# A change to a kernel

A Trainium2 kernel in Tile. Each change is traced through the code before it is run; then its result is given, and at the end why.

## The inputs

From the reference program:

~~~python
D_MODEL = 1024
BATCH = 1
SEQ = 256
DEPTH = 1
D_POOL = D_MODEL // 2
POOL_WINDOWS = (2, 4, 8, 16)
N_POOL_GROUPS = len(POOL_WINDOWS)
POOL_GROUP_DIM = D_POOL // N_POOL_GROUPS
V_HEAD_DIM = 64
N_HEADS = (D_MODEL // 2) // V_HEAD_DIM
D_ATTN = N_HEADS * V_HEAD_DIM
D_MIX = D_POOL + D_ATTN
QK_NOPE_DIM = 64
QK_ROPE_DIM = 32
QK_DIM = QK_NOPE_DIM + QK_ROPE_DIM
Q_LORA_RANK = D_MODEL // 4
KV_LORA_RANK = D_MODEL // 8
ROPE_THETA = 10000.0
Q_BLOCK = 128
D_IN_PROJ = D_POOL + Q_LORA_RANK + KV_LORA_RANK + QK_ROPE_DIM
N_EXPERTS = 32
TOP_K = 4
D_EXPERT = D_MODEL
SWIGLU_ALPHA = 1.702
SWIGLU_LIMIT = 7.0
MOE_BLOCK = 128
RMS_EPS = 1e-6
HEAD_DIM = 64
N_HEADS_2 = D_MODEL // HEAD_DIM
ML_HEADS = N_HEADS_2 // 4
FOX_HEADS = (N_HEADS_2 - ML_HEADS) // 2
MOBA_HEADS = N_HEADS_2 - ML_HEADS - FOX_HEADS
FOX_W = FOX_HEADS * HEAD_DIM
ML_W = ML_HEADS * HEAD_DIM
MOBA_W = MOBA_HEADS * HEAD_DIM
ML_CHUNK = 64
ML_CONV = 4
MOBA_BLOCK = 256
MOBA_TOPK = 3
ALIBI_MAX = 8.0
def setup_inputs(seed=0):
    out = dict(first_inputs(seed))
    for name, value in second_inputs(seed + 1).items():
        if name != "x":
            out[name + "_2"] = value
    return out
def setup_inputs(seed=0):
    import zlib
    import numpy as np
    out = dict(_drawn_inputs(seed))
    spreads = {}
    factors = {'b_gate_up': 8.0,
     'b_down': 8.0,
     'b_ada_2': 5.238,
     'norm1_g_2': 8.0,
     'norm2_g_2': 8.0,
     'fox_f_bias_2': 8.0,
     'fox_q_g_2': 8.0,
     'fox_k_g_2': 8.0,
     'ml_conv_b_2': 64.0,
     'ml_i_bias_2': 64.0,
     'ml_f_bias_2': 8.0,
     'ml_h_g_2': 53.041,
     'moba_q_g_2': 8.0,
     'moba_k_g_2': 8.0}
    for name, (base, spread) in spreads.items():
        noise = np.random.default_rng([zlib.crc32(name.encode()), seed]).standard_normal(out[name].shape)
        drawn = base * np.exp(spread * noise) if base else spread * noise
        out[name] = __import__('jax').numpy.asarray(drawn.astype(out[name].dtype))
    for name, factor in factors.items():
        out[name] = (out[name] * factor).astype(out[name].dtype)
    return out
~~~

## The kernel

This version passes the check below. Parts that the changes do not touch are left out, as marked.

~~~python
import math
from contextlib import contextmanager
import numpy as np
import concourse.bass as bass
import concourse.tile as tile
from concourse import mybir
from concourse._compat import with_exitstack
F32 = mybir.dt.float32
F32R = mybir.dt.float32r
BF = mybir.dt.bfloat16
I32 = mybir.dt.int32
U32 = mybir.dt.uint32
AF = mybir.ActivationFunctionType
OP = mybir.AluOpType
AX = mybir.AxisListType
PSUM = bass.MemoryType.PSUM
P = 128
T = 256
NT = 2
D = 1024
KD = 8
E = 32
CAP = 64
GRP = 4
OVF = 20
NH = 8
FOX, ML, MOBA = 6, 4, 6
FF = 2816
EPS = 1e-6
NEG = -1.0e30
MAGIC = 12582912.0
TWO_PI = 2.0 * math.pi
RING_W = 2048
KEPT = (0, 1, 2, 3, 4, 5, 8)
SPL = (6, 7, 12)
BIG = (10, 11)
YAT = 9
EXTRA = (16, 17, 18, 19, 20, 21) + BIG + (14, 15)
VECS = (("g_attn_norm", 8), ("g_q_a", 2), ("g_kv_a", 1), ("g_out_pool", 4), ("g_out_attn", 4), ("g_ffn_norm", 8),
        ("norm1_g_2", 8), ("norm2_g_2", 8), ("ml_conv_w_2", 16), ("ml_conv_b_2", 4), ("c_2", 8), ("ml_h_g_2", 2),
        ("b_ada_2", 48), ("fox_q_g_2", 1), ("fox_k_g_2", 1), ("moba_q_g_2", 1), ("moba_k_g_2", 1),
        ("g_final", 8), ("pool_scale", 4), ("b_pool", 4))
ROWS = ("b_router", "fox_f_bias_2", "ml_i_bias_2", "ml_f_bias_2")
COLS = {}
NVEC = 0
for _n, _c in VECS:
    COLS[_n] = NVEC
    NVEC += _c
def pack(inputs):
    arrays = {k: np.ascontiguousarray(v) for k, v in inputs.items()}
    cols = []
    for name, n in VECS:
        v = arrays.pop(name).reshape(-1)
        if v.size == 64:
            v = np.concatenate([v, v])
        cols.append(v.reshape(n, P).T)
    rows = np.concatenate([arrays.pop(name).reshape(1, -1) for name in ROWS], axis=1)
    cols.append(np.repeat(rows, P, axis=0))
    cols.append(np.ascontiguousarray(arrays.pop("positions").reshape(NT, P).T).view(np.float32))
    arrays["vecs"] = np.ascontiguousarray(np.concatenate(cols, axis=1))
    arrays["w_router"] = np.ascontiguousarray(arrays["w_router"].reshape(KD, P, E).transpose(1, 0, 2))
    bias = arrays["b_gate_up"].reshape(E, 2, 2, 512).transpose(2, 0, 1, 3)
    arrays["bias"] = np.ascontiguousarray(np.repeat(bias[:, None], 2, axis=1).reshape(P, 2, 512))
    def block(name, k, nk, o, n):
        w = arrays[name]
        w = w.reshape(-1, P, w.shape[-1])
        return w[k:k + nk, :, o:o + n].transpose(1, 0, 2)
    moe = np.empty((E, 6, P, 2 * RING_W), np.float32)
    wg, wd = arrays["w_gate_up"].reshape(E, 4, 2, P, 2 * D), arrays["w_down"].reshape(E, 2, 4, P, D)
    moe[:, :4] = wg.transpose(0, 1, 3, 2, 4).reshape(E, 4, P, 4 * D)
    moe[:, 4:] = wd.transpose(0, 1, 3, 2, 4).reshape(E, 2, P, 4 * D)
    rest = [block(*src).reshape(-1) for _, src in specs() if len(src) == 5 and src[0] != "moe"]
    for name in {src[0] for _, src in specs() if len(src) == 5 and src[0] != "moe"} | {"w_gate_up", "w_down"}:
        arrays.pop(name, None)
    arrays["moe"] = moe
    arrays["rest"] = np.concatenate(rest)
    return arrays
def specs():
    out = []
    def add(key, *src):
        out.append((key, src))
    for k, n in W_R:
        add(("w_r", k), "w_in", k, n, 512, 416)
    for k in range(0, KD, 4):
        add(("w_u", k), "w_in", k, 4, 0, 512)
    add("w_q_b", "w_q_b", 0, 2, 0, 768)
    add("w_kv_b", "w_kv_b", 0, 1, 0, 1024)
    nada = [0]
    def ada(n):
        for i in range(nada[0], nada[0] + n):
            o, m, k, j = ADA[i]
            add(("ada", i), "w_ada_2", k, j, o, m)
        nada[0] += n
    for g in HEAD:
        if g == "pool":
            add("w_pool", "w_pool", 0, 4, 0, P)
        elif g == "ada":
            ada(1)
        elif g < 2:
            add(("w_op", g), "w_out", 0, 4, g * 512, 512)
        else:
            add(("w_out", g), "w_out", g, 2, 0, 1024)
    def dn(e):
        n = 2 if e == E - 1 else 4
        for k in range(0, KD, n):
            add(("dn", e, k), "moe", e, 4 + k // 4, k % 4, n)
    for e in range(E):
        for k in range(0, KD, 2):
            add(("gu", e, k), "moe", e, k // 2, 0, 2)
            if (e, k) == BD_AT:
                add(("bd",), "b_down")
        if e and e != OVF + 1:
            dn(e - 1)
        if e in (OVF, E - 1):
            dn(e)
    off = {"fq": (0, 384), "fk": (384, 384), "fv": (768, 390), "mqk": (1158, 512), "mv": (1670, 256),
           "mo": (1926, 264), "bq": (2190, 384), "bk": (2574, 384), "bv": (2958, 384)}
    for g in PROJ:
        if isinstance(g, int):
            ada(g)
            continue
        h = int(g[-1])
        add((g[:-1], h), "w_in_2", 4 * h, 4, *off[g[:-1]])
    for k in range(0, KD, 2):
        add(("wo2", k), "w_out_2", k, 2, 0, 1024)
    ada(4)
    for b in range(FF // 256):
        add(("fg", b), "w_gate_up_2", 0, KD, b * 256, 256)
        add(("fu", b), "w_gate_up_2", 0, KD, FF + b * 256, 256)
        add(("fd", b), "w_down_2", 2 * b, 2, 0, 1024)
    return out
RS = -1.0 / 8192
PROJ = ('fv0', 3, 'fv1', 'mo0', 1, 'mo1', 1, 'fq0', 1, 'fq1', 'fk0', 'fk1', 1, 'mqk0', 1, 2, 'mqk1', 'mv0', 1, 'mv1',
        'bq0', 1, 'bq1', 'bk0', 'bk1', 'bv0', 'bv1')
ADA = [(0, 2048, k, 1) for k in range(8)] + [(2048, 2048, k, 1) for k in range(8)] + [
    (4096, 1024, k, 2) for k in range(0, 8, 2)] + [(5120, 1024, k, 2) for k in range(0, 8, 2)]
HEAD = ('ada', 'ada', 'ada', 'pool', 'ada', 'ada', 'ada', 'ada', 'ada', 0, 1, 4, 6)
W_R = ((0, 2), (2, 2), (4, 4))
WARM = (14, 24)
BD_AT = (9, 6)
MODE = "ddddpppp" "pppppppp" "ddpp" "pppp"
GRPS = (0, 8, 16, 20, 24)
STEPS = (3, 2, 0, 0)
ASTEP = 2
QSTEP = (0, 1)
ADAT = (10, 11, 13, 15, 15, 15, 16, 17, 18, 20, 20, 20, 20)
F1 = 2
HT = 3
W1 = (2, 0, 1, 1, 1, 1, 0, 0, 0)
W2 = (1, 1, 1, 1, 1, 1, 2, 2, 1, 1, 2, 1)
W3 = (2, 1, 2, 0, 1, 2, 2, 1, 2)
LAST = ('gu', 31, 4)
SCAT_AT, TURN_AT = 1, 5
class Net:
    def __init__(self, ctx, tc, a, out):
        self.tc, self.nc, self.a, self.out = tc, tc.nc, a, out
        self.const = ctx.enter_context(tc.tile_pool(name="const", bufs=1))
        self.ringp = ctx.enter_context(tc.tile_pool(name="ring", bufs=1))
        self.uid = 0
        self.space = [None] * 7
        self.phase(F32, 0, 1, 2, 3, 4)
        self.phase(F32R, 5)
        self.slots, self.held_by = sorted(KEPT + SPL + (YAT,)), {}
        self.kept = set(KEPT)
        self.turn = {"s": 0, "b": 0, "c": 0}
        self.ps = ctx.enter_context(tc.tile_pool(name="ps", bufs=4, space=PSUM))
        self.loads, self.tiles = [], {}
        self.issued = 0
    @contextmanager
    def ordered(self, *engines):
        bb = self.nc.cur_bb.bb
        n = len(bb.instructions)
        yield
        last = {}
        info = mybir.DependencyInfo(mybir.DependencyClass.NoSync, mybir.DependencyReason.DATA)
        for i in bb.instructions[n:]:
            if i.engine in engines:
                if i.engine in last:
                    self.tc.add_manual_dep(i, last[i.engine], info, reason="ordered")
                last[i.engine] = i.name
    def nm(self, s):
        self.uid += 1
        return f"{s}_{self.uid}"
    def tl(self, pool, shape, tag, bufs=1, dt=F32):
        return pool.tile(shape, dt, name=self.nm(tag), tag=tag, bufs=bufs)
    def acc(self):
        return self.ps.tile([P, 512], F32, name=self.nm("acc"), tag="acc", bufs=4)
    def tr(self):
        return self.ps.tile([P, 512], F32, name=self.nm("tr"), tag="tr", bufs=4)
    def plan(self, key, src, shape):
        self.loads.append((key, src, shape))
    def pick(self, n):
        free = [g for g in self.slots if self.issued < self.last or g in self.kept]
        if n == 1:
            return free[:1]
        for i, g in enumerate(free):
            if g ^ 1 in free[:i]:
                return [g & ~1, g | 1]
        return []
    def granule(self, g, n=1):
        return self.space[g // 2][:, g % 2 * RING_W:(g % 2 + n) * RING_W]
    def pump(self, upto=None):
        while self.issued < (upto or len(self.loads)):
            key, src, shape = self.loads[self.issued]
            n = 1
            for s in shape[1:]:
                n *= s
            got = self.pick(1 if n <= RING_W else 2)
            if not got:
                return
            for g in got:
                self.slots.remove(g)
            self.held_by[key] = got
            v = self.granule(got[0], len(got))[:shape[0], :n]
            if len(shape) == 3:
                v = v.rearrange("p (a b) -> p a b", a=shape[1])
            self.tc.keep_in_program_order(self.nc.sync.dma_start(v, src))
            self.tiles[key] = v
            self.issued += 1
    def phase(self, dt, *which):
        for i in which:
            self.space[i] = self.ringp.tile([P, RING_W * 2], dt, name=self.nm("ring"), tag=f"ring{i}", bufs=1)
    def next_of(self, tag, dt=F32R):
        i = self.turn[tag]
        self.turn[tag] = i + 1
        if tag == "c":
            return self.ringp.tile([P, RING_W], dt, name=self.nm("cols"), tag=f"cols{i % 2}", bufs=1)
        return self.granule((SPL if tag == "s" else BIG)[i % (3 if tag == "s" else 2)])
    def big(self, shape, dt, tag="b"):
        n = 1
        for d in shape[1:]:
            n *= d
        t = self.next_of(tag, dt)[:shape[0], :n]
        return t.rearrange("p (a b) -> p a b", a=shape[1])
    def deepen(self, ep):
        self.phase(F32, 5)
        self.slots.remove(12)
        self.space += [ep.tile([P, 2 * RING_W], F32, name=f"extra{i}") for i in range(4)]
        self.slots += EXTRA
        self.pump()
    def borrow(self, pool, dt):
        self.space[6] = pool.tile([P, RING_W], dt, name=self.nm("ring"))
    def chunk(self, key):
        return self.tiles[key]
    def release(self, key):
        self.slots += self.held_by.pop(key)
        self.pump()
    def table(self, i):
        nc = self.nc
        return nc.scalar.add_instruction(mybir.InstLoadActFuncSet(name=nc.get_next_instruction_name(),
                                                                  act_func_set_id=i, ins=[], outs=[]))
    def vcol(self, name, i=0, n=1):
        o = COLS[name] + i
        return self.vt[:, o:o + n]
    def mm(self, out, l, r, start, stop):
        self.nc.tensor.matmul(out, lhsT=l, rhs=r, start=start, stop=stop, skip_group_check=True)
    def mm3(self, out, l, r, start, stop):
        self.mm(out, l[0], r[0], start, False)
        self.mm(out, l[1], r[0], False, False)
        self.mm(out, l[0], r[1], False, stop)
    def pair(self, tag="s"):
        return self.next_of(tag)
# ... lines 263 to 276 left out
    def halves(self, w, t, pool=None):
        n = 1
        for d in w.shape[1:]:
            n *= d
        if pool is None:
            hi, lo = t[:, :n], t[:, RING_W // 2:RING_W // 2 + n]
        else:
            hi, lo = (self.tl(pool, [P, 1024], t, 3, F32R)[:, :n] for t in ("wh", "wl"))
        if len(w.shape) == 3:
            hi, lo = (t.rearrange("p (a b) -> p a b", a=w.shape[1]) for t in (hi, lo))
        return hi, lo
# ... lines 288 to 317 left out
    def meansq(self, dst, src, n, scratch):
        self.nc.scalar.activation(scratch, src, AF.Square, bias=0.0, scale=1.0 / math.sqrt(n), accum_out=dst)
    def warm(self, n):
        p = self.tr()
        for i in range(n):
            self.nc.tensor.transpose(p[:, :P], self.ident, self.ident)
    def rows_T(self, src, nk, k0, tt, hi, lo):
        nc = self.nc
        for g in range(0, nk, 4):
            p = self.tr()
            for j in range(4):
                nc.tensor.transpose(p[:, j * P:(j + 1) * P], src[:, (g + j) * P:(g + j + 1) * P], self.ident)
            t = p.rearrange("p (a b) -> p a b", a=4)
            dh, dl = (d[:, k0 + g:k0 + g + 4, tt * P:(tt + 1) * P] for d in (hi, lo))
            nc.scalar.copy(dh, t)
            nc.vector.tensor_tensor(dl, t, dh, op=OP.subtract)
    def plan_loads(self):
        a, at = self.a, 0
# ... lines 336 to 354 left out
    def constants(self):
        nc, a, c = self.nc, self.a, self.const
        self.eps = c.tile([P, 1], F32, name="eps")
        nc.vector.memset(self.eps, EPS)
        self.table(6)
        self.x = c.tile([P, NT, D], F32, name="x")
# ... lines 361 to 364 left out
        self.vt = c.tile([P, NVEC + 46 + NT], F32, name="vt")
# ... lines 366 to 368 left out
        self.ident = c.tile([P, P], F32, name="ident")
# ... lines 370 to 372 left out
    def constants2(self, hp):
        nc, a, c = self.nc, self.a, self.const
        self.dist = ji = c.tile([P, T], F32, name="ji")
# ... lines 376 to 378 left out
        self.tri = c.tile([P, P], F32, name="tri")
        nc.vector.tensor_scalar(self.tri, ji[:, :P], 0.0, None, op0=OP.is_ge)
        self.stri = c.tile([P, P], F32, name="stri")
        nc.vector.tensor_scalar(self.stri, ji[:, :P], 0.0, None, op0=OP.is_gt)
        self.ones = c.tile([P, P], F32, name="ones")
        nc.vector.memset(self.ones, 1.0)
        self.mask = c.tile([P, T], F32, name="mask")
# ... lines 386 to 388 left out
        self.iota_e = c.tile([P, E], F32, name="iota_e")
        nc.gpsimd.iota(self.iota_e, pattern=[[1, E]], base=0, channel_multiplier=0, allow_small_or_imprecise_dtypes=True)
        self.iota_c = c.tile([P, CAP], F32, name="iota_c")
# ... lines 392 to 394 left out
        self.bgu = c.tile([P, 2, 512], F32R, name="bgu")
        self.selb = c.tile([P, 2, E], F32, name="selb")
    def constants3(self):
        nc = self.nc
        nc.gpsimd.tensor_tensor(self.wrt, self.wrt, self.vcol("g_ffn_norm", 0, KD)[:, :, None].to_broadcast([P, KD, E]),
                                op=OP.mult)
        nc.gpsimd.memset(self.selb, 0.0)
        for q in range(4):
            r = slice(32 * q, 32 * q + 32)
            nc.gpsimd.tensor_copy(self.selb[r, q // 2, :], self.ident[r, r])
# ... lines 405 to 502 left out
    def head(self):
        nc, c = self.nc, self.const
        tl = self.tl
        with self.tc.tile_pool(name="hp", bufs=1, reuse_waits="tile") as hp:
# ... lines 507 to 514 left out
            ET = mybir.EngineType
# ... lines 516 to 530 left out
            H = lambda k, tt: (Hh[:, k, tt * P:(tt + 1) * P], Hl[:, k, tt * P:(tt + 1) * P])
# ... lines 532 to 611 left out
            def scores(h, p):
                self.mm(p[:, 0:P], qT[:, h, 0:P], kT[:, h, 0:P], True, True)
                self.mm(p[:, P:384], qT[:, h, P:T], kT[:, h, :], True, True)
            def finish(h, p, r):
                i = h // 2
                ya = tl(hp, [P, NT, P], "ya", 2)
                nc.vector.tensor_tensor(ya.rearrange("p t (h d) -> p t h d", h=2), p, r, op=OP.mult)
                late.append((i, ya))
            def flush():
                while late:
                    i, ya = late.pop()
                    q = self.tr()
                    for tt in range(NT):
                        nc.tensor.transpose(q[:, tt * P:(tt + 1) * P], ya[:, tt, :], self.ident)
                    nc.scalar.copy(Mh[:, 4 + i, :], q[:, :T])
                    nc.vector.tensor_tensor(Ml[:, 4 + i, :], q[:, :T], Mh[:, 4 + i, :], op=OP.subtract)
                    for tt in range(NT):
                        self.meansq(mq[:, tt, i:i + 1], ya[:, tt, :], 512, scr[:, tt * P:(tt + 1) * P])
            def wsplit(k, n):
                if k < 4:
                    return self.split(self.chunk(("w_op", n))[:, k:k + 2, :], hp, self.vcol("g_out_pool", k, 2))
                w = self.chunk(("w_out", k))[:, :, n * 512:(n + 1) * 512]
                return self.split(w, hp, self.vcol("g_out_attn", k - 4, 2))
            def wmm(p, w, k, tt, k0):
                for j in range(2):
                    l = (Mh[:, k + j, tt * P:(tt + 1) * P], Ml[:, k + j, tt * P:(tt + 1) * P])
                    self.mm3(p, l, (w[0][:, j], w[1][:, j]), k + j == k0, k + j == k0 + 3)
            def wadd(p, r, tt, n):
                d = self.x[:, tt, n * 512:(n + 1) * 512]
                nc.vector.scalar_tensor_tensor(d, p, r[:, tt:tt + 1], d, op0=OP.mult, op1=OP.add)
            def inv(ms, tag):
                r = self.rsqrt_act(hp, ms, tag, NT)
                nc.vector.tensor_scalar(r, r, -0.5, None, op0=OP.mult)
                return r
# ... lines 646 to 756 left out
    def ada_setup(self):
        nc, c = self.nc, self.const
        self.cs = c.tile([P, KD], F32, name="cs")
        v = self.vcol("c_2", 0, KD)
        nc.scalar.activation(self.cs, v, AF.Exp, bias=0.0, scale=-1.0)
        nc.vector.tensor_scalar(self.cs, self.cs, 1.0, None, op0=OP.add)
        nc.vector.reciprocal(self.cs, self.cs)
        nc.vector.tensor_tensor(self.cs, self.cs, v, op=OP.mult)
        self.mod = c.tile([P, 48], F32, name="mod")
        self.adan, self.aacc = 0, None
        self.mr = c.tile([P, 512], F32, name="mr")
# ... lines 768 to 807 left out
    def ada_to(self, n):
        self.ada_step(n - self.adan)
    def ada_finish(self, o, m):
        nc = self.nc
        n = m // 512
        p = self.tr()
        for i in range(4):
            nc.tensor.transpose(p[:, i * P:(i + 1) * P], self.mr[:, i * P:(i + 1) * P], self.ident)
        p = p.rearrange("p (i j x) -> p i j x", i=4, j=4)[:, :, :, 0]
        c = o // P
        d = self.mod[:, c:c + 4 * n].rearrange("p (j i) -> p i j", i=4)
        nc.vector.tensor_tensor(d, p[:, :, :n], self.vcol("b_ada_2", c, 4 * n).rearrange("p (j i) -> p i j", i=4), op=OP.add)
        if n < 4:
            nc.vector.tensor_tensor(d, p[:, :, n:], d, op=OP.add)
    def late_constants(self):
        nc, c = self.nc, self.const
        self.ada_finish(0, 2048)
        self.A1 = c.tile([P, KD], F32, name="A1")
        nc.vector.scalar_tensor_tensor(self.A1, self.mod[:, 8:16], 1.0, self.vcol("norm1_g_2", 0, KD), op0=OP.add,
                                       op1=OP.mult)
        self.qg = c.tile([P, 2], F32, name="qg")
        for i, n in enumerate(("fox", "moba")):
            nc.vector.scalar_tensor_tensor(self.qg[:, i:i + 1], self.vcol(n + "_q_g_2"), 0.125 * RS * RS,
                                           self.vcol(n + "_k_g_2"), op0=OP.mult, op1=OP.mult)
    def rowbc(self, dst, colsl, scale=1.0):
        nc = self.nc
        for n in range(2):
            p = self.tr()
            for j in range(4):
                k = n * 4 + j
                self.mm(p[:, j * P:(j + 1) * P], colsl[:, k:k + 1].to_broadcast([P, P]), self.ident, True, True)
            nc.scalar.activation(dst[:, n * 512:(n + 1) * 512], p, AF.Copy, scale=scale)
    def route_tiles(self, hp):
        tl = self.tl
        self.rt = [tl(self.const, [P, NT, n], t) for n, t in ((E, "lg"), (8, "v8"))]
        self.rt += [tl(hp, [P, NT, 8], "i8", 1, U32), tl(hp, [P, NT, 8], "if8")]
        self.hs = tl(hp, [P, NT, 2], "hs")
        self.hT = [tl(hp, [P, 4, T], "hT")]
        for t, n in (("msf", 1), ("raf", 1), ("rbf", 1), ("rao", NT), ("rbo", NT)):
            tl(hp, [P, n], t, 2)
    def route_setup(self, hp):
        c, tl = self.const, self.tl
        self.hh = self.big([P, NT, D], F32R, "c")
        self.hl = self.big([P, NT, D], F32R, "c")
        self.hT.append(tl(hp, [P, 1024], "wh", 3).rearrange("p (a b) -> p a b", a=4))
        self.lp = self.tr()
        self.G, self.rk, self.sel = (c.tile([P, NT, E], F32, name=n) for n in ("G", "rk", "sel"))
        self.rf = c.tile([P, NT], F32, name="rf")
# ... lines 856 to 869 left out
    def route_split(self, tt, n):
        nc = self.nc
        sl = slice(n * 512, (n + 1) * 512)
        x = self.x[:, tt, sl]
        hi = nc.scalar.copy(self.hh[:, tt, sl], x)
        lo = nc.vector.tensor_tensor(self.hl[:, tt, sl], x, self.hh[:, tt, sl], op=OP.subtract)
        if n:
            self.tc.keep_in_program_order(hi)
            self.tc.keep_in_program_order(lo)
# ... lines 879 to 904 left out
    def gate_values(self, mp):
        nc, sel = self.nc, self.sel
        lg, v8 = self.rt[:2]
        ex = self.tl(mp, [P, NT, E], "ex")
        nv = self.tl(mp, [P, NT], "nv")
        gs = self.tl(mp, [P, NT], "gs")
        keep = self.tc.keep_in_program_order
        keep(nc.vector.tensor_scalar(nv, v8[:, :, 0], -1.0, None, op0=OP.mult))
        for tt in range(NT):
            keep(nc.scalar.activation(ex[:, tt, :], lg[:, tt, :], AF.Exp, bias=nv[:, tt:tt + 1], scale=1.0))
        for tt in range(NT):
            keep(nc.vector.scalar_tensor_tensor(ex[:, tt, :], ex[:, tt, :], 1.0, sel[:, tt, :], op0=OP.mult, op1=OP.mult,
                                                accum_out=gs[:, tt:tt + 1]))
        nc.vector.reciprocal(gs, gs)
        for tt in range(NT):
            nc.vector.tensor_scalar(self.G[:, tt, :], ex[:, tt, :], gs[:, tt:tt + 1], None, op0=OP.mult)
    def counts(self, mp):
        nc = self.nc
        p = self.tr()
        for tt in range(NT):
            self.mm(p[:, 0:E], self.ones, self.sel[:, tt, :], tt == 0, tt == 1)
        cm = self.tl(mp, [P, 1], "cm")
        nc.vector.tensor_reduce(out=cm, in_=p[:, 0:E], axis=AX.X, op=OP.max)
        self.cmax = mp.tile([P, 1], I32, name="cmax")
        nc.vector.tensor_copy(self.cmax, cm)
        self.cnt = mp.tile([P, E], I32, name="cnt")
        nc.vector.tensor_copy(self.cnt, p[:, 0:E])
        self.Go = mp.tile([P, NT, E], F32, name="Go")
        nc.vector.scalar_tensor_tensor(self.Go, self.rk, float(CAP) + 0.5, self.G, op0=OP.is_gt, op1=OP.mult)
    def moe(self):
        nc, c, tl = self.nc, self.const, self.tl
        with self.tc.tile_pool(name="mp", bufs=1, reuse_waits="tile") as mp, \
                self.tc.tile_pool(name="ep", bufs=1, side="right", reuse_waits="tile") as ep:
            self.deepen(ep)
            xg, ST, pend = {}, {}, {}
            PM = {}
            acts, turned = {}, {}
            def select(g):
                e0 = g * GRP
                Pm = tl(mp, [P, NT, GRP, CAP], "Pm", 1, F32R)
                for tt in range(NT):
                    nc.vector.tensor_tensor(Pm[:, tt], self.rk[:, tt, e0:e0 + GRP][:, :, None].to_broadcast([P, GRP, CAP]),
                                            self.iota_c[:, None, :].to_broadcast([P, GRP, CAP]), op=OP.is_equal)
                PM[g] = Pm
            def scale(g):
                rg = tl(mp, [P, GRP * CAP], "rg")
                p = self.tr()
                for tt in range(NT):
                    self.mm(p[:, :256], self.rf[:, tt:tt + 1].to_broadcast([P, P]),
                            PM[g][:, tt].rearrange("p a b -> p (a b)").bitcast(F32), tt == 0, tt == 1)
                nc.scalar.copy(rg, p[:, :256])
                return rg
            def part(g, p, k, i):
                src = (self.hh, self.hl)[i]
                for j in range(2):
                    for tt in range(NT):
                        self.mm(p[:, j * 256:(j + 1) * 256], src[:, tt, (k + j) * P:(k + j + 1) * P],
                                PM[g][:, tt].rearrange("p a b -> p (a b)"), i + j + tt == 0, i == 1 and tt == 1)
            def evac(g, p, k, rg):
                x = tl(mp, [P, 2, GRP * CAP], "xg", 4)
                for j in range(2):
                    nc.vector.scalar_tensor_tensor(x[:, j, :], p[:, j * 256:(j + 1) * 256], self.vcol("g_ffn_norm", k + j), rg,
                                                   op0=OP.mult, op1=OP.mult)
                xg[g, k] = x
            def gather(g, rg, k):
                p = self.tr()
                part(g, p, k, 0)
                part(g, p, k, 1)
                evac(g, p, k, rg)
            def gather_first():
                select(0)
                self.route_split(1, 1)
                ps = [self.tr(), self.tr(), self.acc(), self.acc()]
                for k in range(0, KD, 2):
                    part(0, ps[k // 2], k, 0)
                rg = scale(0)
                for k in range(0, KD, 2):
                    part(0, ps[k // 2], k, 1)
                    evac(0, ps[k // 2], k, rg)
                self.gate_values(mp)
            def scat_T(g):
                s_ = tl(mp, [P, GRP, T], "ST", 1, F32R)
                for e in range(0, GRP, 2):
                    p = self.tr()
                    for j in range(2):
                        for tt in range(NT):
                            for s in range(2):
                                self.mm(p[64 * s:64 * s + 64, j * T + tt * P:j * T + (tt + 1) * P],
                                        PM[g][:, tt, e + j].bitcast(F32), self.ident, True, True)
                    nc.vector.tensor_copy(s_[:, e:e + 2, :], p.rearrange("p (a b) -> p a b", a=2))
                ST[g] = s_
            def gate_up(e, rg, hooks):
                g, i = divmod(e, GRP)
                pg, pu = self.acc(), self.acc()
                sb = tl(mp, [P, 2, CAP], "sb", 2, F32R)
                nc.gpsimd.tensor_copy(sb, self.selb[:, :, e:e + 1].to_broadcast([P, 2, CAP]))
                for h, d in enumerate((pg, pu)):
                    self.mm(d, sb.rearrange("p a b -> p (a b)"), self.bgu[:, h, :], True, False)
                for k in range(KD):
                    w = self.chunk(("gu", e, k - k % 2))[:, k % 2]
                    for d, o in ((pg, 0), (pu, 1024)):
                        for s in range(2):
                            nc.tensor.matmul(d[64 * s:64 * s + 64, :], lhsT=xg[g, k - k % 2][:, k % 2, i * CAP:(i + 1) * CAP],
                                             rhs=w[:, o + s * 512:o + (s + 1) * 512], start=False, stop=k == KD - 1,
                                             skip_group_check=True)
                    if k % 2:
                        self.release(("gu", e, k - 1))
                    if rg is not None and k % 2:
                        gather(g + 1, rg, k - 1)
                    if k in hooks:
                        hooks[k]()
                acts[e] = self.swiglu(mp, pg, pu)
            def turn(e):
                act = acts.pop(e)
                p = self.tr()
                for j in range(4):
                    nc.tensor.transpose(p[:, j * P:(j + 1) * P], act[:, j * P:(j + 1) * P], self.ident)
                aT = turned[e] = tl(mp, [P, 4, P], "aT", 1)
                nc.scalar.activation(aT.rearrange("p a b -> p (a b)"), p, AF.Copy, scale=0.5)
                if e == E - 1:
                    self.tc.keep_in_program_order(self.table(6))
            def down(e):
                aT = turned.pop(e)
                pd = self.tr()
                n = 2 if e == E - 1 else 4
                for k in range(KD):
                    w = self.chunk(("dn", e, k - k % n))
                    for s in range(2):
                        nc.tensor.matmul(pd[64 * s:64 * s + 64, :], lhsT=aT[:, k % 4, (k // 4) * 64:(k // 4) * 64 + 64],
                                         rhs=w[:, k % n, s * 512:(s + 1) * 512], start=k == 0, stop=k == KD - 1,
                                         skip_group_check=True)
                    if k % n == n - 1 and (e, k) != (OVF, KD - 1):
                        self.release(("dn", e, k + 1 - n))
                yh, yl = tl(mp, [P, 512], "gc", 1, F32R), tl(mp, [P, 512], "uc", 1, F32R)
                i = nc.scalar.copy(yh, pd)
                j = nc.vector.tensor_tensor(yl, pd, yh, op=OP.subtract)
                if e == E - 1:
                    keep = self.tc.keep_in_program_order
                    keep(i)
                    keep(j)
                    self.phase(F32R, 3, 5)
                    w = self.chunk(("fv", 0))
                    self.pre = [(w[:, 2 * q:2 * q + 2, :], *self.halves(w[:, 2 * q:2 * q + 2, :], self.pair("bs"[q])))
                                for q in range(2)]
                    for w, hi, lo in self.pre:
                        keep(nc.scalar.copy(hi, w))
                pend[e] = yh, yl
            def scatter(e):
                g, i = divmod(e, GRP)
                ys = pend.pop(e)
                for tt in range(NT):
                    for s in range(2):
                        p = self.tr()
                        for j in range(2):
                            ins = nc.tensor.matmul(p, lhsT=ST[g][64 * s:64 * s + 64, i, tt * P:(tt + 1) * P],
                                                   rhs=ys[j][64 * s:64 * s + 64, :], start=j == 0, stop=j == 1)
                            self.tc.keep_in_program_order(ins)
                        d = self.x[:, tt, s * 512:(s + 1) * 512]
                        ins = nc.vector.scalar_tensor_tensor(d, p, self.G[:, tt, e:e + 1], d, op0=OP.mult, op1=OP.add)
                        if e == E - 1:
                            self.tc.keep_in_program_order(ins)
            def b_down():
                GT = tl(mp, [E, T], "Pm")
                p = self.tr()
                for tt in range(NT):
                    nc.tensor.transpose(p[:E, tt * P:(tt + 1) * P], self.G[:, tt, :], self.ident)
                nc.vector.tensor_copy(GT, p[:E, :T])
                for tt in range(NT):
                    for n in range(2):
                        p = self.tr()
                        i = nc.tensor.matmul(p, lhsT=GT[:, tt * P:(tt + 1) * P], rhs=self.chunk(("bd",))[:, n * 512:(n + 1) * 512], start=True,
                                             stop=True)
                        self.tc.keep_in_program_order(i)
                        d = self.x[:, tt, n * 512:(n + 1) * 512]
                        nc.vector.tensor_tensor(d, p, d, op=OP.add)
                self.release(("bd",))
            gather_first()
            rg = None
            for e in range(E):
                hooks = {}
                if e - 2 in pend:
                    hooks[SCAT_AT] = lambda e=e: scatter(e - 2)
                if e - 1 in acts:
                    hooks[TURN_AT] = lambda e=e: turn(e - 1)
                gate_up(e, rg, hooks)
                rg = None
                if e - 1 in turned:
                    down(e - 1)
                if e == 0:
                    self.counts(mp)
                    self.late_constants()
                if e % GRP == 1 and e // GRP not in ST:
                    scat_T(e // GRP)
                if e == BD_AT[0]:
                    b_down()
                if e % GRP == GRP - 2 and e // GRP + 1 < E // GRP:
                    select(e // GRP + 1)
                    rg = scale(e // GRP + 1)
                if e in (OVF, E - 1):
                    turn(e)
                    scatter(e - 1)
                    if e // GRP not in ST:
                        scat_T(e // GRP)
                    down(e)
                if e == OVF:
                    scatter(e)
                    self.overflow(mp, self.granule(self.held_by["dn", e, 4][0], 2))
                    self.release(("dn", e, 4))
                if e == E - 3:
                    self.gF = self.big([P, 1, D], F32, "c")[:, 0]
                    self.rowbc(self.gF, self.vcol("g_final", 0, KD))
            self.y = self.granule(YAT).rearrange("p (a b) -> p a b", a=NT)
            self.s = self.const.tile([P, NT, 4], F32, name="sz")
            scr = tl(mp, [P, D], "sg", 1, BF)
            def sums(tt, h):
                x, y, s = self.x, self.y, self.s[:, tt]
                sl = slice(h * 512, (h + 1) * 512)
                (nc.vector if tt else nc.gpsimd).tensor_tensor(y[:, tt, sl], x[:, tt, sl], self.gF[:, sl], op=OP.mult)
                if tt and h:
                    nc.vector.tensor_tensor_reduce(out=scr[:, sl], in0=x[:, tt, sl], in1=x[:, tt, sl], scale=1.0 / D,
                                                   scalar=0.0, op0=OP.mult, op1=OP.add, accum_out=s[:, h:h + 1])
                else:
                    self.meansq(s[:, h:h + 1], x[:, tt, sl], D, scr[:, sl])
                self.meansq(s[:, 2 + h:3 + h], y[:, tt, sl], D, scr[:, sl])
            scatter(E - 1)
            for tt in range(NT):
                for h in range(2):
                    sums(tt, h)
    def swiglu(self, mp, pg, pu):
        nc = self.nc
        gc = mp.tile([P, 512], F32, name=self.nm("gc"), tag="gc", bufs=1)
        sg = mp.tile([P, 512], F32, name=self.nm("sg"), tag="sg", bufs=1)
        uc = mp.tile([P, 512], F32, name=self.nm("uc"), tag="uc", bufs=1)
        nc.vector.tensor_scalar(gc, pg, 7.0, None, op0=OP.min)
        nc.scalar.activation(sg, gc, AF.Tanh, scale=0.851)
        nc.vector.tensor_scalar(uc, pu, 7.0, -7.0, op0=OP.min, op1=OP.max)
        nc.vector.scalar_tensor_tensor(uc, uc, 1.0, gc, op0=OP.add, op1=OP.mult)
        nc.vector.scalar_tensor_tensor(sg, sg, 1.0, uc, op0=OP.add, op1=OP.mult)
        return sg
    def overflow(self, mp, room):
        nc, tc, a = self.nc, self.tc, self.a
        wm = a["moe"]
        bg = a["b_gate_up"].rearrange("l e n -> (l e) n")
        def piece(src):
            w = mp.tile([P, 512], F32, name=self.nm("ow"), tag="Pm", bufs=1)
            nc.sync.dma_start(w, src)
            return w
        def expert(e, tt, hT):
            pd = [self.acc(), self.acc()]
            for n in range(2):
                ps = [self.acc(), self.acc()]
                for k in range(KD):
                    for i in range(2):
                        c = i * 1024 + n * 512
                        o = k % 2 * 2048 + c
                        w = piece(wm[bass.ds(e, 1), k // 2, :, o:o + 512].rearrange("o p n -> p (o n)"))
                        self.mm(ps[i], hT[:, k, :], w, k == 0, k == KD - 1)
                gu = []
                for i in range(2):
                    c = i * 1024 + n * 512
                    b = room[:, 1024 + 512 * i:1536 + 512 * i]
                    nc.sync.dma_start(b, bg[bass.ds(e, 1), c:c + 512].to_broadcast([P, 512]))
                    nc.vector.tensor_tensor(b, ps[i], b, op=OP.add)
                    gu.append(b)
                act = self.swiglu(mp, gu[0], gu[1])
                p = self.tr()
                for j in range(4):
                    nc.tensor.transpose(p[:, j * P:(j + 1) * P], act[:, j * P:(j + 1) * P], self.ident)
                aT = mp.tile([P, 4, P], F32, name=self.nm("oT"), tag="aT", bufs=1)
                nc.scalar.activation(aT.rearrange("p a b -> p (a b)"), p, AF.Copy, scale=0.5)
                for k in range(4):
                    for i in range(2):
                        c = k * 1024 + i * 512
                        w = piece(wm[bass.ds(e, 1), 4 + n, :, c:c + 512].rearrange("o p n -> p (o n)"))
                        self.mm(pd[i], aT[:, k, :], w, n + k == 0, n == 1 and k == 3)
            for i in range(2):
                d = self.x[:, tt, i * 512:(i + 1) * 512]
                nc.vector.scalar_tensor_tensor(d, pd[i], self.Go[:, tt, bass.ds(e, 1)], d, op0=OP.mult, op1=OP.add)
        m = nc.values_load(self.cmax[0:1, 0:1], min_val=0, max_val=T)
        with tc.If(m > CAP):
            for tt in range(NT):
                hT = room[:, :1024].rearrange("p (a b) -> p a b", a=KD)
                for g in range(0, KD, 4):
                    h = room[:, 2048:2560]
                    sl = slice(g * P, g * P + 512)
                    nc.vector.tensor_tensor(h, self.hh[:, tt, sl], self.hl[:, tt, sl], op=OP.add)
                    nc.vector.tensor_scalar(h, h, self.rf[:, tt:tt + 1], None, op0=OP.mult)
                    p = self.tr()
                    for j in range(4):
                        nc.tensor.transpose(p[:, j * P:(j + 1) * P], h[:, j * P:(j + 1) * P], self.ident)
                    nc.vector.tensor_tensor(hT[:, g:g + 4, :], p.rearrange("p (a b) -> p a b", a=4),
                                            self.vcol("g_ffn_norm", g, 4)[:, :, None].to_broadcast([P, 4, P]), op=OP.mult)
                with tc.For_i(0, E, 1) as e:
                    n = nc.values_load(self.cnt[0:1, bass.ds(e, 1)], min_val=0, max_val=T)
                    with tc.If(n > CAP):
                        expert(e, tt, hT)
    def rsqrt_neg2(self, pool, v, n, tag):
        nc = self.nc
        r = self.tl(pool, [P, n], "ra" + tag)
        t = self.tl(pool, [P, n], "rb" + tag)
        nc.scalar.activation(r, v, AF.Ln, bias=0.0, scale=1.0)
        nc.scalar.activation(r, r, AF.Exp, bias=0.0, scale=-0.5)
        nc.vector.tensor_tensor(t, r, r, op=OP.mult)
        nc.vector.tensor_tensor(t, t, v, op=OP.mult)
        nc.vector.scalar_tensor_tensor(t, t, 3.0, r, op0=OP.subtract, op1=OP.mult)
        return t
    def row_scale(self, bp, r):
        nc = self.nc
        p = self.tr()
        for tt in range(NT):
            i = nc.tensor.matmul(p[:, tt * P:(tt + 1) * P], lhsT=r[:, tt:tt + 1].to_broadcast([P, P]), rhs=self.ident,
                                 start=True, stop=True)
            self.tc.keep_in_program_order(i)
        t = self.tl(bp, [P, T], "rw")
        nc.scalar.activation(t, p[:, :T], AF.Copy, scale=-0.5)
        return t
    def columns(self, x):
        ps = []
        for k in range(0, KD, 2):
            p = self.acc().rearrange("p (a b) -> p a b", a=2)
            for j in range(2):
                for tt in range(NT):
                    self.nc.tensor.transpose(p[:, j, tt * P:(tt + 1) * P], x[:, tt, (k + j) * P:(k + j + 1) * P], self.ident)
            ps.append(p)
        return ps
    def modulate(self, bp, ps, Xh, Xl, A, sh, r, then=None):
        nc = self.nc
        for k in range(0, KD, 2):
            t = self.tl(bp, [P, 2, T], "ht", 2)
            for j in range(2):
                c = k + j
                nc.vector.scalar_tensor_tensor(t[:, j], ps[k // 2][:, j], A[:, c:c + 1], r, op0=OP.mult, op1=OP.mult)
                nc.scalar.activation(Xh[:, c, :], t[:, j], AF.Identity, bias=sh[:, c:c + 1], scale=1.0)
                nc.vector.scalar_tensor_tensor(Xl[:, c, :], t[:, j], sh[:, c:c + 1], Xh[:, c, :], op0=OP.add, op1=OP.subtract)
            if then and k == 0:
                then()
    def block2(self):
        nc, x, tl = self.nc, self.x, self.tl
        with self.tc.tile_pool(name="bp", bufs=1, reuse_waits="tile") as bp:
            self.borrow(bp, F32R)
            s, y = self.s, self.y
            v = tl(bp, [P, NT, 2], "vz")
            self.adat = iter(ADAT + (20,) * 20)
            self.g1 = []
            ps = self.columns(y)
            self.ada_to(next(self.adat))
            nc.vector.tensor_tensor(v, s[:, :, 0:4:2], s[:, :, 1:4:2], op=OP.add)
            nc.vector.tensor_scalar(v[:, :, 0], v[:, :, 0], EPS, None, op0=OP.add)
            nc.vector.scalar_tensor_tensor(v[:, :, 1], v[:, :, 0], EPS, v[:, :, 1], op0=OP.mult, op1=OP.add)
            r = self.rsqrt_neg2(bp, v.rearrange("p a b -> p (a b)"), 2 * NT, "z").rearrange("p (a b) -> p a b", a=NT)
            low = lambda w, hi, lo: self.tc.keep_in_program_order(nc.vector.tensor_tensor(lo, w, hi, op=OP.subtract))
            low(*self.pre[0])
            rw = self.row_scale(bp, r[:, :, 1])
            self.ada_to(next(self.adat))
            r1 = tl(bp, [P, NT], "r1")
            nc.vector.tensor_scalar(r1, r[:, :, 0], -0.5, None, op0=OP.mult)
            Xh = self.big([P, KD, T], F32R, "c")
            Xl = self.big([P, KD, T], F32R, "c")
            self.modulate(bp, ps, Xh, Xl, self.A1, self.mod[:, 0:8], rw, lambda: low(*self.pre[1]))
            self.pre = [t[1:] for t in self.pre]
            def rescale():
                for tt in range(NT):
                    i = nc.scalar.activation(x[:, tt, :], y[:, tt, :], AF.Copy, scale=r1[:, tt:tt + 1])
                    self.tc.keep_in_program_order(i)
            g2 = self.tl(bp, [P, D], "g2")
            self.mixer(bp, Xh, Xl, g2, rescale)
            Xh = self.big([P, KD, T], F32R, "c")
            Xl = self.big([P, KD, T], F32R, "c")
            A2 = self.tl(bp, [P, KD], "A2")
            nc.vector.scalar_tensor_tensor(A2, self.mod[:, 32:40], 1.0, self.vcol("norm2_g_2", 0, KD), op0=OP.add,
                                           op1=OP.mult)
            scr = tl(bp, [P, D], "scr", 1, BF)
            s = tl(bp, [P, NT, 2], "vy")
            v = tl(bp, [P, NT], "vx")
            for tt in range(NT):
                for h in range(2):
                    self.meansq(s[:, tt, h:h + 1], x[:, tt, h * 512:(h + 1) * 512], D, scr[:, :512])
            ps = self.columns(x)
            self.ada_to(22)
            nc.vector.scalar_tensor_tensor(v, s[:, :, 0], EPS, s[:, :, 1], op0=OP.add, op1=OP.add)
            rw = self.row_scale(bp, self.rsqrt_neg2(bp, v, NT, "y"))
            self.ada_to(24)
            self.modulate(bp, ps, Xh, Xl, A2, self.mod[:, 24:32], rw)
            self.ffn(bp, Xh, Xl, g2)
    def mixer(self, bp, Xh, Xl, g2, rescale):
        nc, x = self.nc, self.x
        def tl(shape, tag, bufs=1, dt=F32):
            return self.tl(bp, shape, tag, bufs, dt)
        def proj(name, n, p):
            for h in range(2):
                w = self.chunk((name, h))
                for q in range(2):
                    s = self.pre.pop(0) if self.pre else self.split(w[:, 2 * q:2 * q + 2, :])
                    for kk in range(2):
                        k = 4 * h + 2 * q + kk
                        for tt in range(NT):
                            l = (Xh[:, k, tt * P:(tt + 1) * P], Xl[:, k, tt * P:(tt + 1) * P])
                            self.mm3(p[tt][:, :n], l, (s[0][:, kk, :], s[1][:, kk, :]), k == 0, k == KD - 1)
                    if q:
                        self.release((name, h))
                    yield
        def xs(name, n):
            p = [self.acc(), self.acc()]
            for _ in proj(name, n, p):
                pass
            return p
        def take(gen, n):
            for _ in range(n):
                next(gen, None)
# ... lines 1314 to 1324 left out
            def transposed():
                for tt in range(NT):
                    q = self.tr()
                    for j in range(3):
                        nc.tensor.transpose(q[:, j * P:(j + 1) * P], sq[:, tt, j * P:(j + 1) * P], self.ident)
                    qv = q[:, :384].rearrange("p (a b) -> p a b", a=3)
                    if gain is None:
                        nc.scalar.copy(out[:, :, tt * P:(tt + 1) * P], qv)
                    else:
                        nc.scalar.activation(out[:, :, tt * P:(tt + 1) * P], qv, AF.Copy, scale=gain)
# ... lines 1335 to 1337 left out
        def to_Y(k, y, gain=None):
            p = self.tr()
            for tt in range(NT):
                nc.tensor.transpose(p[:, tt * P:(tt + 1) * P], y[:, tt, :], self.ident)
            if gain is not None:
                t = tl([P, T], "yt", 2)
                nc.vector.tensor_scalar(t, p[:, :T], gain, None, op0=OP.mult)
            else:
                t = p[:, :T]
            nc.scalar.copy(Yh[:, k, :], t)
            nc.vector.tensor_tensor(Yl[:, k, :], t, Yh[:, k, :], op=OP.subtract)
# ... lines 1349 to 1356 left out
        def p_fv():
            p = xs("fv", 390)
            for tt in range(NT):
                nc.scalar.copy(fv[:, tt, :], p[tt][:, :384])
                nc.vector.tensor_tensor(z[:, tt, 0:6], p[tt][:, 384:390], self.rv[:, 32:38], op=OP.add)
        def p_mo():
            p = xs("mo", 264)
            for tt in range(NT):
                nc.scalar.activation(mo[:, tt, :], p[tt][:, 8:264], AF.Tanh, scale=0.5)
                nc.vector.tensor_tensor(it[:, tt, :], p[tt][:, 0:4], self.rv[:, 38:42], op=OP.add)
                nc.vector.tensor_tensor(z[:, tt, 6:10], p[tt][:, 4:8], self.rv[:, 42:46], op=OP.add)
# ... lines 1368 to 1403 left out
        def qkmm(p, qT, kT, pr, b, last):
            q, k = qT[b:b + 64, pr], kT[b:b + 64, pr]
            self.mm(p[:, 0:P], q[:, 0:P], k[:, 0:P], True, last)
            self.mm(p[:, P:384], q[:, P:T], k, False, last)
        def add_row(p, i, start):
            self.mm(p[:, 0:384], sel[:, i:i + 1].to_broadcast([20, P]), rT, start, True)
        def fin(k0):
            def f(h, p):
                k = k0 + h // 2
                nc.scalar.copy(Yh[:, k, :], p)
                nc.vector.tensor_tensor(Yl[:, k, :], p, Yh[:, k, :], op=OP.subtract)
            return f
# ... lines 1416 to 1419 left out
        def fox(point):
            def scores(h, p):
                qkmm(p, qT0, kT0, h // 2, (h % 2) * 64, False)
                add_row(p, h, False)
            self.attention(bp, FOX, scores, lambda h: self.mask, lambda h, kt: fv[:, kt, h * 64:(h + 1) * 64], 1.0, fin(0),
                           self.tr, point, True)
# ... lines 1426 to 1516 left out
        def moba(point):
            self.attention(bp, MOBA, lambda h, p: qkmm(p, qT1, kT1, h // 2, (h % 2) * 64, True), lambda h: al[0][:, h, :],
                           lambda h, kt: bv[:, kt, h * 64:(h + 1) * 64], 1.0, fin(5), self.tr, point, True)
        def fill1():
            yield from conv()
            p = [self.acc(), self.acc()]
            yield from proj("mv", 256, p)
            for tt in range(NT):
                nc.scalar.copy(mv[:, tt, :], p[tt][:, :256])
        def fill2():
            t = None
            for name, dst, gain in (("bq", qT1, self.qg[:, 1:2]), ("bk", kT1, None), ("bv", None, None)):
                p = [self.acc(), self.acc()]
                for i, _ in enumerate(proj(name, 384, p)):
                    if i == HT and t:
                        t()
                    yield
                if dst is not None:
                    t = heads(p, dst, gain)
            for tt in range(NT):
                nc.scalar.copy(bv[:, tt, :], p[tt][:, :384])
        al = []
        def slopes(n):
            if not al:
                al.append(tl([P, MOBA, T], "al"))
            for h in range(n, n + 2):
                i = nc.vector.scalar_tensor_tensor(al[0][:, h, :], self.dist, 2.0 ** (-8.0 * (h + 1) / MOBA), self.mask,
                                                   op0=OP.mult, op1=OP.add)
                self.tc.keep_in_program_order(i)
# ... lines 1546 to 1548 left out
            def prepare(k):
                ws[k] = self.split(self.chunk(("wo2", k - k % 2))[:, k % 2, :])
            def early(q):
                w = self.chunk(("fg", 0))
                self.pre.append(self.split(w[:, 4 * q:4 * q + 4, :], pin=True))
            def part(k, tt, n, last):
                l = (Yh[:, k, tt * P:(tt + 1) * P], Yl[:, k, tt * P:(tt + 1) * P])
                self.mm3(po[tt][n], l, [t[:, n * 512:(n + 1) * 512] for t in ws[k]], k == 0, last)
            def add(tt, n):
                d = self.x[:, tt, n * 512:(n + 1) * 512]
                t = tl([P, 512], "sq", 2)
                keep = self.tc.keep_in_program_order
                keep(nc.vector.tensor_tensor(t, po[tt][n], self.g1[0][:, n * 512:(n + 1) * 512], op=OP.mult))
                keep(nc.vector.tensor_tensor(d, t, d, op=OP.add))
# ... lines 1563 to 1587 left out
        def ada():
            self.ada_to(next(self.adat))
            if self.adan >= 16 and not self.g1:
                self.g1.append(tl([P, D], "q4", 3))
                self.ada_finish(2048, 2048)
                self.rowbc(self.g1[0], self.mod[:, 16:24])
        def flush():
            for f in late:
                f()
            late.clear()
# ... lines 1598 to 1612 left out
        def b1(h, c):
            if c == 0:
                flush()
            take(f1, W1[h // 2 * 3 + c])
            if c == 2:
                ada()
        def b2(h, c):
            if c == 0:
                flush()
                if h < 3:
                    slopes(2 * h)
            take(f2, W2[h * 3 + c])
            if c == 2:
                ada()
        def b3(h, c):
            if h and c == 0:
                flush()
            take(f3, W3[h // 2 * 3 + c])
            if h == 0 and c == 2:
                flush()
# ... lines 1633 to 1674 left out
        def down(b):
            w = self.chunk(("fd", b))
            ah, al = act.pop(b)
            ws = []
            for j in range(2):
                ws.append(self.split(w[:, j, :]))
            for tt in range(NT):
                for n in range(2):
                    for j in range(2):
                        self.mm3(po[tt][n], (ah[:, j, tt * P:(tt + 1) * P], al[:, j, tt * P:(tt + 1) * P]),
                                 [t[:, n * 512:(n + 1) * 512] for t in ws[j]], b == 0 and j == 0, b == nb - 1 and j == 1)
            self.release(("fd", b))
# ... lines 1687 to 1703 left out
def build(ctx, tc, a, out):
    n = Net(ctx, tc, a, out)
    n.plan_loads()
    n.last = [l[0] for l in n.loads].index(LAST)
    n.constants()
    n.head()
    n.moe()
    n.block2()
_OUTS = [((1, 256, 1024), "float32")]
def kernel(**inputs):
# ... lines 1714 to 1720 left out
    for name, a in pack(inputs).items():
        arrays[f"in_{name}_dram"] = a
        args[name] = nc.dram_tensor(f"in_{name}_dram", a.shape, _mybir.dt.from_np(a.dtype), kind="ExternalInput").ap()
    shape, dtype = _OUTS[0]
    out = nc.dram_tensor("out_0_dram", shape, _mybir.dt.from_np(_np.dtype(dtype)), kind="ExternalOutput").ap()
# ... lines 1726 to 1730 left out
~~~

## The check

Each version is built for the chip and then run in the instruction-level simulator with its race detector on. The run must end, and the outputs must be finite and agree with the reference within bounds. A version can fail by a data race, a semaphore race, a deadlock, NaN or inf, wrong values, a read of memory that it has not written, or a refusal by the build. The simulator fills memory that was never written with NaN and refuses most reads of bytes that still belong to an earlier tile. Tile gives a tile its slot at its first write; tiles of one tag take their slots in the order in which the code first writes them, while other ready work may be reordered; a deadlock over slots is found when the kernel is built.

## Change 1, to the kernel above

~~~diff
--- before.py
+++ after.py
@@ -22,7 +22,7 @@
 E = 32
 CAP = 64
 GRP = 4
-OVF = 20
+OVF = 30
 NH = 8
 FOX, ML, MOBA = 6, 4, 6
 FF = 2816
@@ -1102,7 +1102,8 @@
                     rg = scale(e // GRP + 1)
                 if e in (OVF, E - 1):
                     turn(e)
-                    scatter(e - 1)
+                    if e - 1 in pend:
+                        scatter(e - 1)
                     if e // GRP not in ST:
                         scat_T(e // GRP)
                     down(e)
~~~

### Trace

1. Hunk one sets `OVF = 30`. It moves the held `("dn", OVF, 4)` chunk, the call to `overflow`, and the load order in `specs()`. Tags touched through `overflow` are `Pm`, `aT`, `gc`, `sg`, `uc`, PSUM `acc`/`tr`, and reads of `self.hh`, `self.hl`, `self.rf`, `self.cnt`, `self.Go`. Hunk two guards `scatter(e - 1)` with `if e - 1 in pend:`.

2. Does the load order still match consumption? `if e and e != OVF + 1` gives, at e=30, `gu 30`, `dn 29`, then `dn 30` from `if e in (OVF, E - 1)`. At e=31 it gives `gu 31`, skips `dn 30`, then `dn 31` with n=2. A middle trip, e=20, now plans only `dn 19`; e=21 plans `dn 20`. The loop consumes the same sequence: `down(19)` at 20, `down(20)` at 21, `down(29)` and `down(30)` at 30, `down(31)` at 31. Agreement holds.

3. Does the guard cover the dictionary pops? At e=30 the hooks run `scatter(28)` and `turn(29)`; then `down(29)` sets `pend[29]`. The OVF branch runs `turn(30)`, `scatter(29)`, `down(30)`, and then `scatter(30)` empties `pend`. At e=31, neither 29 in `pend` nor 30 in `acts` holds, so `hooks` is empty; 30 is not in `turned`. `turn(31)` runs, `if e - 1 in pend` is false for 30, then `down(31)` follows and `scatter(31)` closes the phase. Without the guard `pend.pop(30)` would raise a KeyError; the guard closes that.

4. Is `ST[7]` present? At e=29, `e % GRP == 1` builds `scat_T(7)`, so the `not in ST` tests at 30 and 31 skip. At e=20 the old early `scat_T(5)` no longer happens, but e=21 builds it before `scatter(20)`, which runs at hook k=1 of e=22. This closes.

5. Is `room` two granules? `dn 30` has n=4, thus 4*1024 = 4096 elements, above `RING_W`, so `pick(2)` returns an aligned pair. `(e, k) != (OVF, KD - 1)` keeps it held through `down(30)`, and `overflow` is followed by the release. Its load precedes `LAST = ('gu', 31, 4)`, so the restriction to `kept` is not yet active. The F32R `phase(F32R, 3, 5)` comes only in `down(31)`. This closes.

6. Is `Pm` free for `piece`? `select(7)` at e=26 made the last selection; its last reader is `scat_T(7)` at e=29, before `overflow`. `aT` of 30 is read by `down(30)`, earlier too. This closes.

7. Are `hh` and `hl` still live at e=30? `route_setup` takes both through `big(..., "c")`, one after the other, hence the two tags `cols0` and `cols1`, each `bufs=1`. At e=29, `if e == E - 3` executes `self.gF = self.big([P, 1, D], F32, "c")[:, 0]`, a third allocation on the same pair. By `i % 2`, whatever the starting parity, it shares a tag with one of those operands, with `hh` if no unseen `"c"` allocation lies between. `rowbc(self.gF, ...)` then writes it with `nc.scalar.activation`.

8. In the earlier order, `overflow` at e=20 and the gather for group 7 (during e=27) read `hh`/`hl` before e=29, so `gF` could take the slot. Now `overflow` at e=30 contains `nc.vector.tensor_tensor(h, self.hh[:, tt, sl], self.hl[:, tt, sl], op=OP.add)`, traced after `gF`'s first write. Both operands are read, so either parity is hit. `If` does not remove the access from the build, even if `m > CAP` is false at run time.

9. What follows? The old tile's release depends on all of its accessors, including those inside the `If`. `gF`'s activation needs that release to get the single slot. The `If` is scheduled as a unit after the block that holds `rowbc`; if that block must be completed first, the activation waits for reads that lie behind it. That is a cycle over slots. Could the activation slip past the `If`? Only if the `If` were scheduled ahead of it; the `If` and its `For_i` are separate blocks, and nothing printed moves `rowbc` behind them. If the slot were handed over early instead, the reads would meet `gF`'s data, a stale-tile read.

10. Remaining places: `self.Go` and `self.cnt` are written in `counts` at e=0 in `mp` tiles of their own; `rf` lies in `const`. No new operand breaks an engine rule, and no tile grows.

11. Ranking: the `cols` slot conflict between `gF` (e=29) and the `hh`/`hl` reads in `overflow` (e=30) comes first and does not depend on data. The forecast is a deadlock over that slot, found at build; a read of another tile's bytes is the lesser alternative.

Verdict before the run: it deadlocks (chance of passing: 8 in 100).

### Result

The version deadlocked.

~~~text
DeadlockException: Deadlock detected!
Tile cols_774_4730 (needed by I-4736, InstActivation from kernel.py::839) is waiting for a slot of tag 'cols0' of pool 'ring' (bufs=1); all of that tag's slots are held by cols_191_1088.
Tile tr_805_4915 (needed by I-4912, BassTileConditionalBlock from kernel.py::1185) is waiting for a slot of tag 'tr' of pool 'ps' (bufs=4); only 2 of that tag's slots are held (by tr_775_4731, tr_776_4737), but this control-flow block can't start until as many are free as its body uses.
If the tiles on a line above must be live at the same time, raise bufs= for their tag or give some of them another tag.
  line 1727, in kernel: with _tile.TileContext(nc) as tc:
~~~

## Trying a fix

Steps 7 to 9 found it: `cols_774_4730` is `gF`, `cols_191_1088` the `c` tile on `cols0`, likely `hh`. Activation I-4736 waits for that slot; block I-4912, its last reader, waits for `tr` slots held by `rowbc`'s `tr_775_4731` and `tr_776_4737`. `gF` must follow `overflow`.

~~~diff
--- before.py
+++ after.py
@@ -1112,5 +1112,5 @@
                     self.overflow(mp, self.granule(self.held_by["dn", e, 4][0], 2))
                     self.release(("dn", e, 4))
-                if e == E - 3:
+                if e == E - 2:
                     self.gF = self.big([P, 1, D], F32, "c")[:, 0]
                     self.rowbc(self.gF, self.vcol("g_final", 0, KD))
~~~

At e=30 the `gF` branch stands below the `overflow` call, so every printed reader of `hh` and `hl` precedes the new tile, and both `tr` tiles of `rowbc` come after the block. The alternation of `c` tags is unchanged, and `sums` still reads `gF` later. The remaining risk is a fault hidden by the deadlock, such as another slot wait around the block just before expert 31; tracing had already passed the load bookkeeping. Chance of passing: 88 in 100.

The patched version passed the check.

The run confirms that allocating `gF` below `overflow` at e=30 removes the deadlock; the patched version was not run on a chip. The patch cures the fault and keeps the change. That the two `tr` tiles are `rowbc`'s follows from their numbers: `nm` counts up by one, `gF`'s tile is 774, and the two `self.tr()` calls of `rowbc` that come straight after it take 775 and 776. `E - 2` equals `OVF` only by value, so moving `OVF` to 31 would need this line mended.

## Why change 1 failed

A new tile on a `bufs=1` tag gets the slot at its first write, which has to wait for all accessors of the old tile, reads inside `tc.If` included. Here the control-flow block in turn starts only when as many `tr` slots are free as its body uses. Two of the four are held by `rowbc`'s tiles, whose readers are the waiting activations into `gF`. Together the two waits close the cycle, and neither depends on whether `m > CAP` holds at run time.

Before the change, `overflow` at e=20 and the gather for group 7 at e=27 both came ahead of `gF` at e=29. That order kept the wait for the slot from closing a cycle, and the patched version restores it.

On a chip. The build stops while the instructions are being ordered, so no program exists and nothing reaches a chip.

The trace in hindsight. Steps 7 to 9 decided it. The return leg in step 9 was a guess, marked as conditional ("if that block must be completed first"): the message instead shows the `If` block short of `tr` slots while the activation traced before it has not yet run. Step 9's premise that the `If` has to come after the code that holds `rowbc` is therefore not what closed the cycle. The doubt between a cycle and a stale read is settled for the cycle. Step 7 left the parity open; the message settles the tag. Which of the two operands holds it rests on left-out lines, but both are read. The closures of steps 2 to 6 fit the patched version's pass.

To carry over. When a change moves a late reader of a `bufs=1` tile past another point of the loop, check every later allocation on the same rotating tag between the old place and the new one, reads inside a control-flow block included.
